# A change to a kernel

A Trainium2 kernel in raw Bass. Each change is traced through the code before it is run; then its result is given, and at the end why.

## The inputs

From the reference program:

~~~python
D_MODEL = 1024
BATCH = 1
SEQ = 256
DEPTH = 2
N_A_LAYERS = DEPTH // 2
N_B_LAYERS = DEPTH - N_A_LAYERS
N_DENSE = (DEPTH + 1) // 2
N_MOE = DEPTH // 2
RMS_EPS = 1e-6
A_HEADS = 4
A_INNER = D_MODEL
A_HEAD_DIM = A_INNER // A_HEADS
A_CONV = 4
A_CHUNK = 64
B_HEADS = 16
B_HEAD_DIM = D_MODEL // B_HEADS
B_KV_GROUPS = 4
B_REP = B_HEADS // B_KV_GROUPS
CMP_LEN = 32
CMP_STRIDE = 16
CMP_HIDDEN = 256
SEL_BLOCK = 64
SEL_TOPN = 16
WINDOW = 512
NSA_Q_BLOCK = 32
FORCED_SCORE = 1e4
FFN_DENSE = 2816
N_EXPERTS = 8
TOP_K = 2
FFN_EXPERT = 3584
FFN_TOKEN_BLOCK = 128
kernel_name = "yoco_mlstm_nsa_moe_block"
_drawn_inputs = setup_inputs
def setup_inputs(seed: int = 0) -> dict:
    key = jax.random.key(seed)
    ks = jax.random.split(key, 24)
    f32 = jnp.float32
    def nrm(k, shape, s):
        return jax.random.normal(k, shape, f32) * s
    D = D_MODEL
    HD = B_HEADS * B_HEAD_DIM
    GD = B_KV_GROUPS * B_HEAD_DIM
    i_bias = nrm(ks[4], (N_A_LAYERS, A_HEADS), 0.1)
    f_bias = jnp.linspace(3.0, 6.0, A_HEADS, dtype=f32)[None, :] + nrm(ks[5], (N_A_LAYERS, A_HEADS), 0.1)
    return {
        "x": nrm(ks[0], (BATCH, SEQ, D), 1.0),
        "norm_mix": 1.0 + nrm(ks[1], (DEPTH, D), 0.02),
        "norm_ffn": 1.0 + nrm(ks[2], (DEPTH, D), 0.02),
        "a_w_in": nrm(ks[3], (N_A_LAYERS, D, 4 * A_INNER + 2 * A_HEADS), D ** -0.5),
        "a_b_gate": jnp.concatenate([i_bias, f_bias], axis=-1),
        "a_conv": nrm(ks[6], (N_A_LAYERS, A_CONV, 2 * A_INNER), A_CONV ** -0.5),
        "a_norm_h": 1.0 + nrm(ks[7], (N_A_LAYERS, A_INNER), 0.02),
        "a_w_out": nrm(ks[8], (N_A_LAYERS, A_INNER, D), A_INNER ** -0.5),
        "norm_kv": 1.0 + nrm(ks[9], (D,), 0.02),
        "b_w_kv": nrm(ks[10], (D, 6 * GD), D ** -0.5),
        "b_cmp_pos": nrm(ks[11], (CMP_LEN, 2, B_HEAD_DIM), 0.02),
        "b_cmp_w1": nrm(ks[12], (2, CMP_LEN * B_HEAD_DIM, CMP_HIDDEN), (CMP_LEN * B_HEAD_DIM) ** -0.5),
        "b_cmp_w2": nrm(ks[13], (2, CMP_HIDDEN, B_HEAD_DIM), CMP_HIDDEN ** -0.5),
        "b_w_q": nrm(ks[14], (N_B_LAYERS, D, HD + 3 * B_HEADS), D ** -0.5),
        "b_b_gate": nrm(ks[15], (N_B_LAYERS, 3 * B_HEADS), 0.02),
        "b_w_out": nrm(ks[16], (N_B_LAYERS, HD, D), HD ** -0.5),
        "f_w_gu": nrm(ks[17], (N_DENSE, D, 2 * FFN_DENSE), D ** -0.5),
        "f_w_down": nrm(ks[18], (N_DENSE, FFN_DENSE, D), FFN_DENSE ** -0.5),
        "m_router": nrm(ks[19], (N_MOE, D, N_EXPERTS), D ** -0.5),
        "m_w_gu": nrm(ks[20], (N_MOE, N_EXPERTS, D, 2 * FFN_EXPERT), D ** -0.5),
        "m_w_down": nrm(ks[21], (N_MOE, N_EXPERTS, FFN_EXPERT, D), FFN_EXPERT ** -0.5),
        "norm_final": 1.0 + nrm(ks[22], (D,), 0.02),
    }
def setup_inputs(seed=0):
    import zlib
    import numpy as np
    out = dict(_drawn_inputs(seed))
    spreads = {}
    factors = {'norm_kv': 2.724, 'b_cmp_pos': 3.321, 'b_b_gate': 5.025, 'norm_final': 2.824}
    for name, (base, spread) in spreads.items():
        noise = np.random.default_rng([zlib.crc32(name.encode()), seed]).standard_normal(out[name].shape)
        drawn = base * np.exp(spread * noise) if base else spread * noise
        out[name] = __import__('jax').numpy.asarray(drawn.astype(out[name].dtype))
    for name, factor in factors.items():
        out[name] = (out[name] * factor).astype(out[name].dtype)
    return out
~~~

## The kernel

This version passes the check below. Parts that the changes do not touch are left out, as marked.

~~~python
import concourse.bass as bass
from concourse import mybir
from contextlib import ExitStack
P = 128
D, T = 1024, 256
NT, KD = T // P, D // P
HA, DA = 4, 256
HB, DB, G, R = 16, 64, 4, 4
NC_, CL, CS = 15, 32, 16
CH = 256
FD, NE, FE = 2816, 8, 3584
# ... lines 12 to 20 stand in the diff
UP_SLOTS, DOWN_SLOTS = 28, 14
JOB_SLOTS = UP_SLOTS + DOWN_SLOTS
PAIRS, PAIRS_MAX = NE // 2, NE // 2 + 4
CAP_B = 64
COLS = 2 * PAIRS_MAX + 2
XW = 2 * 16 * G * NC_ + 12
# ... lines 27 to 33 stand in the diff
C_BIF = C_CONV + 64
C_BG = C_BIF + 2
C_POS = C_BG + 48
# ... lines 37 to 40 left out
def trunk(nc, x, packed, wts, moe, norm_ffn1, norm_final, out):
# ... lines 42 to 46 left out
    def sb(name, shape, dt=F32, at=None):
        size = 4
        for n in shape[1:]:
            size *= n
        if at is None:
            at = edge[0]
            edge[0] = (at + size + 31) // 32 * 32
        return nc.alloc_sbuf_tensor_at(name, list(shape), dt, offset=at), at
    raw, raw_at = sb("raw", [P, RAW, SLOT])
    w_hi, _ = sb("w_hi", [P, SPLIT, SLOT], FR)
    w_lo, _ = sb("w_lo", [P, RAW, SLOT], FR, raw_at)
    xs, _ = sb("xs", [P, NT, D])
    xn, xn_at = sb("xn", [P, NT, D])
    ht_hi, ht_at = sb("ht_hi", [P, KD, T], FR)
    ht_lo, _ = sb("ht_lo", [P, KD, T], FR)
    at_hi, a0 = sb("at_hi", [P, 22 * T], FR)
    at_lo, _ = sb("at_lo", [P, 22 * T], FR)
    arena_end = edge[0]
    pk, pk_at = sb("pk", [P, C_END])
    ws_hi, _ = sb("ws_hi", [P, KD, WS + NE], FR)
    ws_lo, _ = sb("ws_lo", [P, KD, WS], FR)
    sg, sg_at = sb("sg", [P, NT, 512])
    av, _ = sb("av", [P, NT, 512])
    ident, ident_at = sb("ident", [P, P])
    tri_mask, _ = sb("tri_mask", [P, T])
    small, small_at = sb("small", [P, 512])
    sel_oh, _ = sb("sel_oh", [P, NT, P])
    slot_iota, _ = sb("slot_iota", [P, P])
    rows, _ = sb("rows", [4, 8, T], F32, sg_at)
    o = a0
    qk, _ = sb("qk", [P, 16, T], F32, o); o += 16 * T * 4
    va, _ = sb("va", [P, NT, HA, DA + 1], F32, o); o += NT * HA * (DA + 1) * 4
    og, _ = sb("og", [P, NT, D], F32, o); o += NT * D * 4
    wd, _ = sb("wd", [P, HA, 384], F32, o); o += HA * 384 * 4
    pd, _ = sb("pd", [P, 2, 384], F32, o); o += 2 * 384 * 4
    nsel, _ = sb("nsel", [4, HA, P], F32, o); o += HA * P * 4
    assert o <= arena_end
    o = a0
    kt, _ = sb("kt", [P, 2, G, T], F32, o); o += 2 * G * T * 4
    vv, _ = sb("vv", [P, NT, 2, G * DB], F32, o); o += NT * 2 * G * DB * 4
    qt, _ = sb("qt", [P, 8, T], F32, o); o += 8 * T * 4
    ct_at = o
    ct, _ = sb("ct", [P, 2, G, T], F32, o); o += 2 * G * T * 4
    xf_at = o
    xf, _ = sb("xf", [P, XW], F32, o); o += (XW * 4 + 31) // 32 * 32
    hidt, _ = sb("hidt", [P, 2, 2, G * NC_], F32, o); o += 4 * G * NC_ * 4
    vbd, _ = sb("vbd", [P, G, R * DB], F32, o); o += G * R * DB * 4
    dat, _ = sb("dat", [P, NT, T], F32, o); o += NT * T * 4
    att, _ = sb("att", [P, 2, 2, 32], F32, o); o += 128 * 4
    gat, _ = sb("gat", [P, NT, 48], F32, o); o += 96 * 4
# ... lines 97 to 106 stand in the diff
    pct, _ = sb("pct", [P, NT, 512], F32, xn_at)
    rows_b, _ = sb("rows_b", [P, 512], F32, xn_at)
    y_hi, _ = sb("y_hi", [P, D], FR, xn_at)
    y_lo, _ = sb("y_lo", [P, D], FR, xn_at + D * 4)
    y_b, _ = sb("y_b", [P, 512], F32, xn_at)
    g1b, _ = sb("g1b", [P, D], F32, sg_at)
    gfb, _ = sb("gfb", [P, D], F32, ht_at)
    dcb, dcb_at = sb("dcb", [P, NT, HB, NC_])
    cval, _ = sb("cval", [P, NT, NC_])
    q_scale, _ = sb("q_scale", [P, HB // 2])
    slope_row, _ = sb("slope_row", [P, HB], F32, dcb_at + 128)
    ones, _ = sb("ones", [P, P])
    tri1, _ = sb("tri1", [P, P])
    tri8, _ = sb("tri8", [P, NE, NE])
    hk_hi, hk_at = sb("hk_hi", [P, KD, T], FR)
    hk_lo, _ = sb("hk_lo", [P, KD, T], FR)
    more_at = (hk_at, pk_at - SLOT * 4)
    assert KD * T * 4 == SLOT * 4 and pk_at - SLOT * 4 == a0 + 22 * T * 4 + 28 * P * 4 and pk_at + SLOT * 4 <= sg_at
    more = [sb(f"more{i}", [P, 2, SLOT], F32, at)[0] for i, at in enumerate(more_at)]
    more_lo = [sb(f"more_lo{i}", [P, 2, SLOT], FR, at)[0] for i, at in enumerate(more_at)]
    at_b, _ = sb("at_b", [P, 28, CAP_B])
    selt, _ = sb("selt", [P, 2, 2 * P], FR, sg_at + 512 * 4)
    gcol, _ = sb("gcol", [P, 2])
    xb, _ = sb("xb", [P, KD, CAP_B], F32, ht_at + 4 * T * 4)
    iot, _ = sb("iot", [P, NE])
    tab, _ = sb("tab", [1, 32], I32)
    posj, _ = sb("posj", [P, NT, COLS])
    gatej, _ = sb("gatej", [P, NT, COLS])
    consts, _ = sb("consts", [P, 4])
    stats, _ = sb("stats", [P, 64])
    cmx, _ = sb("cmx", [P, 2, HB])
    kc, _ = sb("kc", [P, G, 48])
    big8, _ = sb("big8", [P, 2, NT * NE * NE], F32, dcb_at)
    lgt, _ = sb("lgt", [P, NT, P], F32, dcb_at)
    rt, _ = sb("rt", [P, 16, NT * NE])
    picks, _ = sb("picks", [P, 12, NE], F32, dcb_at)
    pwork, _ = sb("pwork", [P, NT, 8, NE], F32, dcb_at + 12 * NE * 4)
    sgb, _ = sb("sgb", [P, 2, 256], F32, ht_at + KD * T * 4 + 4 * T * 4)
    avb, _ = sb("avb", [P, 2, 256], F32, ht_at + KD * T * 4 + 6 * T * 4)
    assert edge[0] <= nc.sbuf_usable_end, edge[0]
    B = [ctx.enter_context(nc.psum_tensor(f"bank{i}", [P, 512], F32)) for i in range(8)]
    def sem(name):
        return ctx.enter_context(nc.semaphore(name))
# ... lines 150 to 160 left out
    s_y, s_xu = sem("y_ready"), sem("x_updated")
# ... lines 162 to 175 left out
    s_w2, s_kc = sem("compressed"), sem("compressed_copied")
    s_qc = sem("q_copied")
    s_ng, s_ngb, s_nge = sem("nsa_gates"), sem("nsa_gates_biased"), sem("nsa_gates_exp")
# ... lines 179 to 187 stand in the diff
    s_selm, s_rank, s_tab = sem("chosen"), sem("ranked"), sem("jobs_ready")
    s_sel, s_gs, s_sgc = sem("one_hot"), sem("places"), sem("places_copied")
    s_gt = sem("gathered_transposed")
# ... lines 191 to 197 left out
    FF0, DN0, KV0, W10, VV0, BO0, N0 = 20, 42, 53, 59, 65, 67, 71
# ... lines 199 to 241 left out
    for n in range(N_TABLE):
        b = buffer(n)
        before = newest.get(b)
# ... lines 245 to 254 left out
        step = load_count[n + 3 * ROUND] - load_count[n + 2 * ROUND]
# ... lines 256 to 269 left out
    def weights(buf, n, b):
        at = w_hi[:, hi_order(n) % SPLIT, :] if buf is w_hi else slot_raw(n) if buf is raw else slot_lo(n)
        return at.rearrange("p (a b) -> p a b", b=b)
    def head(n):
        return n // HB, n % HB
    def slope(h):
        return float(2.0 ** (-8.0 * (h + 1) / HB))
    def pair_banks(p):
        return (B[0], B[1]) if p % 2 else (B[2], B[3])
    def turn_bank(item):
        return B[4 + TURN_RING.index(item) % 2]
    def copied_turns(item):
# ... lines 282 to 292 stand in the diff
        return (B[4], B[5]) if h == HA - 1 else (B[6], B[7])
    def tile_ready(engine, sem_, c, t, n):
        if t == 0:
            engine.wait_ge(sem_, c + 1)
        else:
            engine.wait_ge(s_used, n + 1)
# ... lines 299 to 306 left out
    block = ctx.enter_context(nc.Block())
# ... lines 308 to 365 left out
    def _(pool):
        n = [0]
        g = nc.gpsimd
        def step(ins):
            n[0] += 1
            ins.then_inc(s_pc, 1)
            pool.wait_ge(s_pc, n[0])
        step(g.memset(ident[:], 0.0))
        step(g.affine_select(out=ident[:], in_=ident[:], compare_op=ALU.not_equal, fill=1.0, base=0,
                             pattern=[[-1, P]], channel_multiplier=1))
# ... lines 376 to 380 left out
        step(g.affine_select(out=nsel[:], in_=nsel[:], compare_op=ALU.not_equal, fill=-1.0, base=0,
                             pattern=[[-1, HA], [0, P]], channel_multiplier=1))
        step(g.memset(tri_mask[:], 0.0))
        step(g.affine_select(out=tri_mask[:, 0:P], in_=tri_mask[:, 0:P], compare_op=ALU.is_ge, fill=NEG,
                             base=0, pattern=[[1, P]], channel_multiplier=-1))
# ... lines 386 to 413 left out
        step(g.affine_select(out=tri1[:], in_=tri1[:], compare_op=ALU.is_gt, fill=0.0, base=0,
                             pattern=[[1, P]], channel_multiplier=-1))
        step(g.memset(tri8[:], 1.0))
        step(g.affine_select(out=tri8[:], in_=tri8[:], compare_op=ALU.is_gt, fill=0.0, base=0,
                             pattern=[[1, NE], [-1, NE]], channel_multiplier=0))
# ... lines 419 to 424 left out
        pool.wait_ge(s_xu, 8)
        for t in range(NT):
            step(g.iota(dat[:, t, :], [[-1, T]], base=t * P, channel_multiplier=1, allow_small_or_imprecise_dtypes=True))
            step(g.affine_select(out=dat[:, t, :], in_=dat[:, t, :], compare_op=ALU.is_ge, fill=-NEG,
                                 base=t * P, pattern=[[-1, T]], channel_multiplier=1))
        step(g.memset(xf[:, XW - 12:XW], 0.0))
        step(g.memset(kc[:], 0.0))
# ... lines 432 to 437 stand in the diff
        step(g.tensor_tensor(stats[:, 13:14], stats[:, 13:14], stats[:, 20:21], ALU.add))
        norm_tile(3, 1)
# ... lines 440 to 447 left out
    def _(act):
        a = nc.scalar.activation
        done = [0]
        def split_to(m):
            while done[0] <= min(m, N0 - 1 + TURN):
                n = done[0]
                if is_split(n):
                    act.wait_ge(landed[lander(n)], landing(0, n))
                    if n >= SPLIT:
                        act.wait_ge(s_used, hi_free(n))
                    a(w_hi[:, hi_order(n) % SPLIT, :], slot_raw(n), ACT.Copy).then_inc(s_hi, 1)
                done[0] += 1
        def square(i, t, updates=None, dst=xn):
            if updates is not None:
                act.wait_ge(s_xu, updates + 2 * (t + 1))
            else:
                act.wait_ge(s_x[t], 16)
            a(dst[:, t, :], xs[:, t, :], ACT.Square, accum_out=stats[:, 4 * i + t:4 * i + t + 1]).then_inc(s_sq, 1)
# ... lines 466 to 468 left out
        def tile_high(t, gain, base, banks, pairs=range(4)):
            for b in pairs:
                act.wait_ge(s_xt, base + 4 * t + b + 1)
                for k in (2 * b, 2 * b + 1):
                    ins = a(ht_hi[:, k, t * P:(t + 1) * P], B[banks[b]][:, (k % 2) * P:(k % 2 + 1) * P], ACT.Copy,
                            scale=pk[:, C_GAIN + 8 * gain + k:C_GAIN + 8 * gain + k + 1])
                ins.then_inc(s_hth, 1)
        def ht_high(p, gain, base, dst=ht_hi, banks=(0, 1, 2, 3)):
# ... lines 477 to 487 left out
        a(ws_hi[:, :, 0:WS], pk[:, C_WS:C_END].rearrange("p (k n) -> p k n", k=KD), ACT.Copy).then_inc(s_wshi, 1)
# ... lines 489 to 493 left out
        def em_rows():
# ... lines 495 to 497 left out
            a(small[:, 16:32], B[5][:, 0:16], ACT.Copy).then_inc(s_colc, 1)
# ... lines 499 to 515 left out
        for c in range(2):
            split_to(V0 + 2 * c + 1 + AHEAD)
            for t in range(NT):
                tile_ready(act, s_v, c, t, V0 + 2 * c + 1)
                a(va[:, t, 2 * c:2 * c + 2, 0:DA], B[2 + t - 2 * c][:, :].rearrange("p (h d) -> p h d", h=2),
                  ACT.Copy).then_inc(s_vc, 1)
# ... lines 522 to 555 left out
        def act_high(bank, dst, n):
            act.wait_ge(s_tp, n)
            a(dst, bank, ACT.Copy).then_inc(s_tph, 1)
# ... lines 559 to 579 left out
        for i in range(4):
# ... lines 581 to 584 left out
            if i < 2:
                a(ct[0:64, i, 0::2, :], lower, ACT.Copy).then_inc(s_kva, 1)
                a(ct[64:128, i, 0::2, 0:T - 1], lower[:, :, 1:T], ACT.Copy).then_inc(s_kva, 1)
            else:
                a(kt[0:64, i - 2, 0::2, :], lower, ACT.Copy).then_inc(s_kva, 1)
                a(kt[64:128, i - 2, 0::2, :], lower, ACT.Copy).then_inc(s_kva, 1)
# ... lines 591 to 602 left out
        a(sc[0:WS, 2, 0:T], B[2][0:WS, 0:T], ACT.Copy).then_inc(s_sfc, 1)
        q_copied(2)
        act.wait_ge(s_hidt, 1)
        a(hidt[:].rearrange("p c h n -> p h c n"),
          B[4][:, 0:2 * P].rearrange("p (h c n) -> p h c n", h=2, c=2)[:, :, :, 0:G * NC_], ACT.Copy).then_inc(s_hidc, 1)
        act.wait_ge(s_ngb, 2)
        a(gat[:].rearrange("p t n -> p (t n)"), gat[:].rearrange("p t n -> p (t n)"), ACT.Exp, scale=-1.0).then_inc(s_nge, 1)
        q_copied(3)
        act.wait_ge(s_w2, 1)
        for odd in range(2):
            rows_ = slice(64 * odd, 64 * odd + 64)
            a(kc[rows_, :, 32 * odd:32 * odd + NC_], B[5][rows_, 0:G * NC_].rearrange("p (g n) -> p g n", g=G),
              ACT.Copy).then_inc(s_kc, 1)
        split_to(BO0)
        def v_copied(t):
# ... lines 618 to 621 left out
            a(vv[:, t, :, :], B[7][:, :].rearrange("p (b d) -> p b d", b=2), ACT.Copy).then_inc(s_vvc, 1)
        def cmp_exp(t):
            act.wait_ge(s_cb, t + 1)
            a(pc[:, :, 0:NC_], pc[:, :, 0:NC_], ACT.Exp).then_inc(s_ce, 1)
        def cmp_copied(t):
            act.wait_ge(s_at, copied_turns(("c", t)))
            a(pct[:, t, :], turn_bank(("c", t))[:, :], ACT.Copy).then_inc(s_atc, 1)
        def head_exp(n):
# ... lines 630 to 695 stand in the diff
        split_to(N0 - 1 + TURN)
        def gathered_high(h, bank, a_job):
            act.wait_ge(s_gt, a_job * 2 + (h + 1))
            a(ht_hi[:, 2 * h:2 * h + 2, :].rearrange("p k (o t) -> p (k o) t", o=2),
              bank[:, :].rearrange("p (k t) -> p k t", k=4), ACT.Copy).then_inc(s_gah, 1)
        def rows_b_copied(bank, b_job):
            act.wait_ge(s_gab, b_job + 1)
            a(rows_b[:], bank[:, :], ACT.Copy).then_inc(s_grb, 1)
        def gathered_b(bank, b_job):
            act.wait_ge(s_gtb, b_job + 1)
            a(xb[:].rearrange("p (o k) t -> p o k t", o=2), bank[:, :].rearrange("p (k o t) -> p o k t", k=4, o=2),
              ACT.Copy).then_inc(s_gb, 1)
        def places_copied(job, k):
            act.wait_ge(s_gs, job + 1)
            a(gcol[:, k:k + 1], B[6][:, 2 * P:2 * P + 1], ACT.Copy).then_inc(s_gc, 1)
            a(selt[:, k, :], B[6][:, 0:2 * P], ACT.Copy).then_inc(s_sgc, 1)
# ... lines 712 to 714 left out
        def phase(i, first, up, up_plus, down, gather, gather_job):
# ... lines 716 to 718 left out
            def split(m):
                while nxt[0] <= min(m, length - 1 + (TURN if gather is not None else 0)):
                    n = first + nxt[0]
                    if is_split(n):
                        act.wait_ge(landed[lander(n)], landing(i, n))
                        act.wait_ge(s_used, hi_freed(i, n))
                        a(w_hi[:, hi_order(n) % SPLIT, :], slot_raw(n), ACT.Copy).then_inc(s_hi, 1)
                    nxt[0] += 1
            def used(m):
                act.wait_ge(s_used, i * (2 * JOB_SLOTS) + (first + m + 1))
            def high_a(c, plus):
                act.wait_ge(s_tp, (i + plus) * 7 + (11 + c + 1))
                a(at_hi[:, 4 * c * P:(4 * c + 4) * P], B[4 + c % 2][:, :], ACT.Copy).then_inc(s_tph, 1)
# ... lines 732 to 735 left out
            def turned_b(c):
                act.wait_ge(s_bt, i * 7 + (c + 1))
                src = B[4 + c % 2][:, 0:256].rearrange("p (b o t) -> p o b t", b=2, o=2)
                a(at_b[:, 4 * c:4 * c + 4, :].rearrange("p (o b) t -> p o b t", o=2), src, ACT.Copy).then_inc(s_bat, 1)
            for m in range(DOWN_SLOTS):
# ... lines 741 to 745 left out
                last = up_slot(c, h, 1, paired)
# ... lines 747 to 772 left out
            if down is not None:
                act.wait_ge(s_gc, i * 2 + (down + 1))
                if down == 0:
                    for h in range(2):
# ... lines 777 to 780 left out
                        a(y_hi[:, h * 512:(h + 1) * 512], B[2 + h][:, :], ACT.Copy, scale=gcol[:, 0:1]).then_inc(s_yh, 1)
                else:
                    used(length - 1)
                    a(y_b[:], B[0 if up is None else 2][:, :], ACT.Copy, scale=gcol[:, 1:2]).then_inc(s_yb, 1)
# ... lines 785 to 798 left out
        for n in range(4):
            t, half = divmod(n, 2)
            w = slice(half * 512, half * 512 + 512)
            act.wait_ge(s_xu, rounds * 8 + (17 + n))
# ... lines 803 to 805 left out
    def _(dve):
        v = nc.vector
        done, ch = [0], [0]
        def split_to(m):
            while done[0] <= min(m, N0 - 1 + TURN):
                n = done[0]
                if is_split(n):
                    dve.wait_ge(s_hi, splits_before(n) + 1)
                    v.tensor_tensor(slot_lo(n), slot_raw(n), w_hi[:, hi_order(n) % SPLIT, :].bitcast(F32),
                                    ALU.subtract).then_inc(s_lo, 1)
                done[0] += 1
        def step(ins):
            ch[0] += 1
            ins.then_inc(s_dc, 1)
            dve.wait_ge(s_dc, ch[0])
        def normed_tile(i, t):
            dve.wait_ge(s_rstd, NT * i + t + 1)
            v.tensor_scalar(xn[:, t, :], xs[:, t, :], stats[:, 4 * i + 2 + t:4 * i + 3 + t], None,
                            ALU.mult).then_inc(s_xn, 1)
# ... lines 825 to 827 left out
        def tile_low(p, t, gain, banks, pairs=range(4)):
            for b in pairs:
                dve.wait_ge(s_hth, 8 * p + 4 * t + b + 1)
                for k in (2 * b, 2 * b + 1):
                    dst = ht_lo[:, k, t * P:(t + 1) * P]
                    ins = v.scalar_tensor_tensor(dst, B[banks[b]][:, (k % 2) * P:(k % 2 + 1) * P],
                                                 pk[:, C_GAIN + 8 * gain + k:C_GAIN + 8 * gain + k + 1],
                                                 ht_hi[:, k, t * P:(t + 1) * P].bitcast(F32), ALU.mult, ALU.subtract)
                ins.then_inc(s_htl, 1)
# ... lines 837 to 843 left out
        def residual(stage, banks, last_slot, parts=range(4)):
            for n in parts:
                b = banks[n]
                t, half = divmod(n, 2)
                if n < 3:
                    dve.wait_ge(s_y, 3 * stage + n + 1)
                else:
                    dve.wait_ge(s_used, last_slot + 1)
                xv = xs[:, t, half * 512:(half + 1) * 512]
                v.tensor_tensor(xv, xv, B[b][:, :], ALU.add).then_inc(s_xu, 1)
        normed(0)
        dve.wait_ge(s_hi, 1)
        first = slice(0, SLOT // 2), slice(SLOT // 2, SLOT)
# ... lines 857 to 907 left out
        def weighted(h):
# ... lines 909 to 912 left out
            v.scalar_tensor_tensor(pd[:, h % 2, :], B[4 + h % 2][:, 0:384], DA ** -0.5, wd[:, h, :],
                                   ALU.mult, ALU.mult).then_inc(s_p, 1)
# ... lines 915 to 956 left out
        def dense_low(c):
            for b in range(2 if c < 5 else 1):
                dve.wait_ge(s_tph, 2 * c + b + 1)
                dst = slice((4 * c + 2 * b) * T, (4 * c + 2 * b + 2) * T)
                v.tensor_tensor(at_lo[:, dst], B[4 + b][:, :], at_hi[:, dst].bitcast(F32), ALU.subtract).then_inc(s_tpl, 1)
        for c in range(6):
# ... lines 963 to 968 left out
            for t in range(NT):
# ... lines 970 to 973 left out
                v.scalar_tensor_tensor(av[:, t, 0:width], B[2 + t][:, 0:width], stats[:, 6 + t:7 + t], sg[:, t, 0:width],
                                       ALU.mult, ALU.mult).then_inc(s_mul, 1)
# ... lines 976 to 981 left out
        def token_blocks():
            for c in range(2):
                dve.wait_ge(s_kva, 2 * c + 2)
                dve.wait_ge(s_kvd, 2 * c + 2)
                dst = xf[:, 960 * c:960 * c + 960].rearrange("p (j n) -> p j n", j=16)
# ... lines 987 to 1011 left out
        for n, col in enumerate((8, 36)):
            v.tensor_tensor(gat[:, :, 24 * n:24 * n + 24],
                            B[2][:, T:T + 2 * WS].rearrange("p (t n) -> p t n", t=2)[:, :, col:col + 24],
                            pk[:, C_BG + 24 * n:C_BG + 24 * n + 24].rearrange("p (o n) -> p o n", o=1)
                            .broadcast_to([P, 2, 24]), ALU.add).then_inc(s_ngb, 1)
# ... lines 1017 to 1021 left out
        def cmp_bias(t):
            dve.wait_ge(s_cs, t + 1)
            if t:
                dve.wait_ge(s_at, copied_turns(("c", 0)))
# ... lines 1026 to 1039 left out
        def cmp_probs(t):
# ... lines 1041 to 1045 left out
            v.tensor_tensor(p, p, cmx[:, 1, :].rearrange("p (h o) -> p h o", o=1).broadcast_to([P, HB, NC_]),
                            ALU.mult).then_inc(s_cp, 1)
        def head_bias(n):
            t, h = head(n)
            lk = P * (t + 1)
            dve.wait_ge(s_as, n + 1)
            if n >= SC:
# ... lines 1053 to 1125 stand in the diff
                pos = posj[:, t, j].rearrange("p (o n) -> p o n", o=1).broadcast_to([P, P // cap, cap])
                v.tensor_tensor(sel_oh[:, t, :].rearrange("p (o n) -> p o n", n=cap), iota, pos,
                                ALU.is_equal).then_inc(s_sel, 1)
# ... lines 1129 to 1144 left out
        v.tensor_tensor(r[1], L, r[4][:, :, 0:1].broadcast_to([P, NT, NE]), ALU.subtract).then_inc(s_le, 1)
# ... lines 1146 to 1179 left out
        def job_tables(part):
# ... lines 1181 to 1197 left out
            elif part == 3:
                v.tensor_scalar(large, order, 4.5, None, ALU.is_gt).then_inc(s_dc, 1)
                v.tensor_scalar(number, order, 2.0, -1.0, ALU.mult, ALU.add).then_inc(s_dc, 1)
# ... lines 1201 to 1244 left out
        for part in range(3):
# ... lines 1246 to 1249 left out
        for part in range(3, 6):
            job_tables(part)
        split_to(N0 - 1 + TURN)
        def phase(i, first, up, up_plus, down, gather, gather_job):
# ... lines 1254 to 1264 left out
            def low_a(c, plus):
                dve.wait_ge(s_tph, (i + plus) * 7 + (11 + c + 1))
                dst = slice(4 * c * P, (4 * c + 4) * P)
# ... lines 1268 to 1279 left out
            for m in range(DOWN_SLOTS):
# ... lines 1281 to 1283 left out
                last = up_slot(c, h, 1, paired)
# ... lines 1285 to 1342 left out
    def _(pe):
        mm = nc.tensor.matmul
# ... lines 1345 to 1364 left out
        def turned_x(t, stage, halves, banks):
            for h in halves:
                pe.wait_ge(s_xu, 4 * stage + 2 * t + h + 1)
                for k in range(4 * h, 4 * h + 4):
                    ins = nc.tensor.transpose(B[banks[k // 2]][:, (k % 2) * P:(k % 2 + 1) * P], xs[:, t, k * P:(k + 1) * P],
                                              ident[:])
                    if k % 2:
                        ins.then_inc(s_xt, 1)
# ... lines 1373 to 1381 left out
        def features(n, bank, fresh=None, hi=ht_hi, lo=ht_lo):
# ... lines 1383 to 1391 left out
        def wide(n, b, banks, kt0, nkt, first, last, sem_, hi=hth, lo=htl, fresh=None):
# ... lines 1393 to 1402 left out
        def down(n, banks, kt0, first, last, hi=hth, lo=htl, fresh=None):
# ... lines 1404 to 1415 left out
        def down_two(n, banks, kt0, first, last, turns, fresh=None):
# ... lines 1417 to 1435 left out
        def small_features(bank, fresh=None):
# ... lines 1437 to 1490 left out
        def numerator(h):
# ... lines 1492 to 1501 left out
            mm(n1[:, 0:DA + 1], p[:, T:384], va[:, 1, h, :], start=False, stop=True).then_inc(s_num, 1)
# ... lines 1503 to 1585 left out
        for half in range(2):
            for c in range(2):
                pe.wait_ge(landed[lander(W10 + 2 * half + c)], landing(0, W10 + 2 * half + c))
            for j in range(8):
                jj = 8 * half + j
                for c in range(2):
                    n = W10 + 2 * half + c
                    at = 960 * c + 60 * jj
# ... lines 1594 to 1601 left out
        small_tokens(B[2], sc[0:WS, 2, 0:T]).then_inc(s_ng, 1)
# ... lines 1603 to 1605 left out
        for hb in range(2):
            ins = nc.tensor.transpose(B[4][:, hb * P:(hb + 1) * P], hid[:, hb * P:(hb + 1) * P], ident[:])
# ... lines 1608 to 1610 left out
        def turn_free(item):
            at = TURN_RING.index(item) - 2
            if at >= 0:
# ... lines 1614 to 1621 stand in the diff
            t = head(2 * p)[0]
            lk = P * (t + 1)
            if p >= 2:
                pe.wait_ge(s_ab, 4 * (p - 1))
            for j in range(2):
                h = head(2 * p + j)[1]
                lo = 64 * j
                mm(pair_banks(p)[j][:, 0:2 * lk], qt[lo:lo + 64, h // 2, t * P:(t + 1) * P], kt[lo:lo + 64, :, h // R, 0:lk],
                   start=True, stop=True).then_inc(s_as, 1)
        def values(i, t, ks):
# ... lines 1632 to 1637 stand in the diff
            if ks[-1] == KD - 1:
                if t == 0:
                    if i == 1:
                        ins.then_inc(s_vt, 1)
                else:
                    ins.then_inc(s_used, 1)
# ... lines 1644 to 1649 left out
        def cmp_transposed(t):
            turn_free(("c", t))
            pe.wait_ge(s_cp, t + 1)
            for g in range(G):
                ins = nc.tensor.transpose(turn_bank(("c", t))[:, g * P:(g + 1) * P],
                                          pc[:, g * R:(g + 1) * R, :].rearrange("p h n -> p (h n)"), ident[:])
            ins.then_inc(s_at, 1)
# ... lines 1657 to 1699 stand in the diff
                          weights(w_hi, BO0 + n, 1024)[:, k, w], weights(w_lo, BO0 + n, 1024)[:, k, w],
                          first and k == 0, last and k == 1)
            return ins
# ... lines 1703 to 1710 stand in the diff
        pe.wait_ge(s_ngb, 2)
        pair_scores(0)
        pe.wait_ge(s_hidc, 1)
        w2 = pk[:, C_W2:C_W2 + 256].rearrange("p (c h d) -> p c h d", c=2, h=2)
        for top in (0, 64):
            for hb in range(2):
                mm(B[5][top:top + 64, 0:G * NC_], w2[:, 0, hb, :], hidt[:, 0, hb, :], start=hb == 0, stop=hb == 1)
        for g in range(G):
            for hb in range(2):
                ins = mm(B[6][0:NC_, g * DB:(g + 1) * DB], hidt[:, 1, hb, g * NC_:(g + 1) * NC_], w2[:, 1, hb, :],
# ... lines 1721 to 1723 left out
        pair_scores(1)
        values(0, 0, range(4))
        pe.wait_ge(s_kc, 2)
# ... lines 1727 to 1772 stand in the diff
                if half == 1:
                    ins.then_inc(s_used, 1)
                    if n == 2:
                        turned_x(1, 2, (0,), banks_x)
                elif n == 3:
                    ins.then_inc(s_y, 1)
# ... lines 1779 to 1785 stand in the diff
                ins.then_inc(s_lgt, 1)
        pe.wait_ge(s_wslo, 2)
        logits(0, range(0, 4))
        turned_x(1, 2, (1,), banks_x)
        logits(0, range(4, KD))
        logits(1, range(KD))
        for t in range(NT):
            pe.wait_ge(s_lgc, t + 1)
# ... lines 1794 to 1797 left out
        mm(B[1][:, 2 * NE:4 * NE], ones[:], rt[:, 5, :], start=True, stop=True).then_inc(s_rank, 1)
# ... lines 1799 to 1830 left out
        def gu(i, n, s, bank, kind):
            half = s % 2
            if kind == 0:
                wait_split(i, n)
                for k in range(4):
                    kk = 4 * half + k
                    block = slice((kk % 2) * P, (kk % 2) * P + P)
# ... lines 1838 to 1847 left out
        def down_part(i, n, d, kind, to=2):
            if kind == 0:
                wait_split(i, n)
                pe.wait_ge(s_tpl, i * 7 + (11 + d // 2 + 1))
                for half in range(2):
                    for k in range(2):
                        kk = 2 * d + k
                        block, w = slice(kk * P, (kk + 1) * P), slice(half * 512, half * 512 + 512)
# ... lines 1856 to 1859 left out
            else:
                wait_raw(i, n, to == 0 and d == DOWN_SLOTS - 1)
# ... lines 1862 to 1877 left out
        def phase(i, first, up, up_plus, down, gather_at, gather_job, following):
# ... lines 1879 to 1966 left out
            for n, b in enumerate(scatter_banks(gather_at is None)):
# ... lines 1968 to 1973 left out
                else:
                    own = slice(64 * half, 64 * half + 64)
# ... lines 1976 to 2037 left out
    for n, part in enumerate(parts):
# ... lines 2039 to 2041 left out
        for n, part in enumerate(gated(kp(f["m_w_gu"][0, e]), kp(f["m_w_down"][0, e]), FE)):
# ... lines 2043 to 2052 left out
~~~

## The check

Each version is built for the chip and then run in the instruction-level simulator with its race detector on. The run must end, and the outputs must be finite and agree with the reference within bounds. A version can fail by a data race, a semaphore race, a deadlock, NaN or inf, wrong values, a read of memory that it has not written, or a refusal by the build. The simulator fills memory that was never written with NaN and refuses most reads of bytes that still belong to an earlier tile.

## Change 1, to the kernel above

~~~diff
--- before.py
+++ after.py
@@ -12,9 +12,8 @@
 EPS = 1e-6
 NEG = -1e30
 HP = HB // 2
-TURN_RING = ([("s", 0), ("p", 0), ("c", 0), ("p", 1), ("p", 2), ("p", 3), ("s", 1), ("p", 4), ("p", 5), ("p", 6), ("c", 1), ("p", 7)]
-             + [("h", n) for n in range(HB, HB + 4)] + [("f", 0), ("f", 1)] + [("h", n) for n in range(HB + 4, 2 * HB)]
-             + [("f", 2), ("f", 3)])
+TURN_RING = ([("s", 0), ("p", 0), ("c", 0), ("p", 1), ("p", 2), ("s", 1), ("p", 3), ("p", 4), ("p", 5), ("c", 1), ("p", 6), ("p", 7)]
+             + [("h", n) for n in range(HB, 2 * HB)])
 SLOT = 2048
 RAW, EXTRA, SPLIT = 8, 4, 4
 RING = RAW + EXTRA
@@ -27,7 +26,7 @@
 XM = 64
 AHEAD = 3
 MOE_AHEAD = 5
-SC = 4
+SC = 6
 TURN = 4
 C_GAIN = 0
 C_CONV = C_GAIN + 56
@@ -97,10 +96,9 @@
     coef, _ = sb("coef", [P, 2, 32], F32, o); o += 64 * 4
     assert o <= arena_end, (o, arena_end)
     hid, _ = sb("hid", [P, CH], F32, small_at)
-    sc, _ = sb("sc", [P, SC, 512], F32, xf_at)
-    pt, _ = sb("pt", [P, 4, 4, P], F32, sg_at)
-    xo, _ = sb("xo", [P, NT, D], F32, ct_at)
-    scaled, _ = sb("scaled", [P, 2 * P], F32, xn_at + NT * 512 * 4)
+    sc, _ = sb("sc", [P, 4, 512], F32, xf_at)
+    sc_more, _ = sb("sc_more", [P, SC - 4, 512], F32, xn_at + NT * 512 * 4)
+    pt = [sb("pt_even", [P, 4, 2, 2, P], F32, sg_at)[0], sb("pt_odd", [P, 4, 2, 2, P], F32, ct_at)[0]]
     pc, _ = sb("pc", [P, HB, 32], F32, small_at)
     hg, _ = sb("hg", [P, NT, D], F32, a0 + 28 * P * 4)
     junk, _ = sb("junk", [P, NT, D], F32, a0)
@@ -179,9 +177,9 @@
     s_cs, s_cb, s_ce, s_cp = sem("cmp_scores"), sem("cmp_biased"), sem("cmp_exp"), sem("cmp_probs")
     s_as, s_ab, s_ae = sem("att_scores"), sem("att_biased"), sem("att_exp")
     s_vt, s_vvc = sem("values_of_tile"), sem("values_copied")
-    s_at, s_atc, s_av = sem("att_transposed"), sem("att_t_copied"), sem("att_pair_products")
-    s_ev, s_xo = sem("att_pair_read"), sem("att_pair_out")
-    s_aot, s_aoh, s_aol = sem("att_out_transposed"), sem("att_out_hi"), sem("att_out_lo")
+    s_cf, s_scd, s_scp = sem("coefficients_ready"), sem("second_branch_scaled"), sem("first_branch_scaled")
+    s_at, s_atc, s_av = sem("att_transposed"), sem("att_t_copied"), sem("att_group_products")
+    s_aoh, s_aol = sem("att_out_hi"), sem("att_out_lo")
     s_hgx = sem("gained")
     s_lg, s_le, s_lex = sem("logits"), sem("logits_shifted"), sem("logits_exp")
     s_lgt, s_lgc = sem("logits_turned"), sem("logits_copied")
@@ -282,11 +280,9 @@
         return len([i for i in TURN_RING[:TURN_RING.index(item) + 1] if i[0] in "pch"])
     def prob_turn(n):
         return ("p", n // 2) if n < HB else ("h", n)
-    def prob_place(n):
-        return (n // 2 if n < HB else HP + n - HB) % 4
-    OUT_BANKS = (7, 7, 2, 0)
-    def out_ready(engine, p):
-        engine.wait_ge(s_av, p + 1)
+    def probs(n):
+        return sc[:, n % SC, :] if n % SC < 4 else sc_more[:, n % SC - 4, :]
+    OUT_BANKS = (7, 2, 3, 0)
     def conv_bank(s, b):
         return B[s % 3][:, b * 256:b * 256 + 256] if s else B[6 + b][:, 0:256]
     def num_banks(h):
@@ -432,6 +428,10 @@
         g.memset(vbd[:], 0.0).then_inc(s_const, 1)
         pool.wait_ge(s_hidt, 1)
         g.memset(pc[:], 0.0).then_inc(s_const, 1)
+        for m in range(2 * HB):
+            part = probs(m)[:, 0:P * (head(m)[0] + 1)]
+            pool.wait_ge(s_cf, m // 2 + 1)
+            g.tensor_scalar(part, part, coef[:, 0, m:m + 1], None, ALU.mult).then_inc(s_scp, 1)
         norm_tile(3, 0)
         pool.wait_ge(s_sq, NT * 3 + 2)
         pool.wait_ge(s_sqh, 1)
@@ -630,66 +630,67 @@
             lk = P * (head(n)[0] + 1)
             for b in range(2):
                 act.wait_ge(s_ab, 2 * n + b + 1)
-                v = sc[:, n % SC, b * lk:(b + 1) * lk]
+                v = probs(n)[:, b * lk:(b + 1) * lk]
                 a(v, v, ACT.Exp, bias=att[:, 0, b, n:n + 1], scale=-1.0, accum_out=att[:, 1, b, n:n + 1]).then_inc(s_ae, 1)
         def turned_copied(n):
             item = prob_turn(n)
+            grp, pair, odd = n // R, n % R // 2, n % 2
             act.wait_ge(s_at, copied_turns(item))
-            before = n - 8 if n < HB else 2 * (n - HB + HP - 4) if n - HB < 4 else n - 4
-            if before >= 0:
-                out_ready(act, before // 2)
-            a(pt[:, prob_place(n), :, :], turn_bank(item)[:, :].rearrange("p (b q) -> p b q", b=4), ACT.Copy).then_inc(s_atc, 1)
-        def final_high(f):
-            t, half = divmod(f, 2)
-            act.wait_ge(s_aot, f + 1)
-            a(ht_hi[:, 4 * half:4 * half + 4, t * P:(t + 1) * P],
-              turn_bank(("f", f))[:, :].rearrange("p (k q) -> p k q", k=4), ACT.Copy).then_inc(s_aoh, 1)
+            if grp >= 2:
+                act.wait_ge(s_av, grp - 1)
+            if n < HB:
+                a(pt[grp % 2][:, 0:2, :, pair, :], turn_bank(item)[:, :].rearrange("p (o b q) -> p b o q", o=2, b=2),
+                  ACT.Copy).then_inc(s_atc, 1)
+            else:
+                a(pt[grp % 2][:, :, odd, pair, :], turn_bank(item)[:, :].rearrange("p (b q) -> p b q", b=4), ACT.Copy).then_inc(s_atc, 1)
+        def group_high(grp):
+            t, g = divmod(grp, G)
+            act.wait_ge(s_av, grp + 1)
+            a(ht_hi[:, 2 * g:2 * g + 2, t * P:(t + 1) * P],
+              B[6][:, 0:2 * P].rearrange("p (k q) -> p k q", k=2), ACT.Copy).then_inc(s_aoh, 1)
         head_exp(0)
         head_exp(1)
         for r in range(R):
             a(vbd[32 * r:32 * r + NC_, :, r * DB:(r + 1) * DB],
               B[6][0:NC_, 0:G * DB].rearrange("p (g d) -> p g d", g=G), ACT.Copy).then_inc(s_kc, 1)
-        for p in range(2 * HP):
+        for p in range(2 * HP + 1):
             if p + 1 < 2 * HP:
                 head_exp(2 * p + 2)
-            if p in (0, 5):
-                cmp_exp(p // 5)
-            turned_copied(2 * p + (p < HP))
+            if p in (0, 4):
+                cmp_exp(p // 4)
+            if p:
+                turned_copied(2 * p - 2 + (p <= HP))
             if p + 1 < 2 * HP:
                 head_exp(2 * p + 3)
-            if p >= HP:
-                turned_copied(2 * p + 1)
+            if p > HP:
+                turned_copied(2 * p - 1)
             if p == 0:
                 v_copied(0)
+            if p == 1:
                 cmp_copied(0)
-            if p == 2:
-                split_to(BO0 + 1)
             if p == 6:
                 cmp_copied(1)
             if p == 7:
                 v_copied(1)
-            if p == 9:
-                final_high(0)
-                final_high(1)
-            if p in (10, 12):
-                split_to(BO0 + 2 + (p - 10) // 2)
-        final_high(2)
-        final_high(3)
-        out_ready(act, 2 * HP - 1)
+            if p >= 3 and p % 2:
+                group_high((p - 3) // 2)
+            if p in (4, 6, 8):
+                split_to(BO0 + p // 2 - 1)
+        group_high(2 * G - 1)
         act.dma_start(g1b[:], norm_ffn1.partition_broadcast(P).rearrange("p a d -> p (a d)")).then_inc(s_g1b, 16)
         square(3, 0, 8)
         split_to(N0)
-        tile_high(0, 6, 24, (1, 3, 6, 7))
+        tile_high(0, 6, 24, (1, 7, 6, 2))
         split_to(N0 + 1)
-        tile_high(1, 6, 24, (4, 5, 2, 0), (0, 1))
+        tile_high(1, 6, 24, (4, 5, 3, 0), (0, 1))
         act.wait_ge(s_xu, 11)
         a(xn[:, 1, 0:512], xs[:, 1, 0:512], ACT.Square, accum_out=stats[:, 20:21]).then_inc(s_sqh, 1)
         act.wait_ge(s_xu, 12)
         a(xn[:, 1, 512:D], xs[:, 1, 512:D], ACT.Square, accum_out=stats[:, 13:14]).then_inc(s_sq, 1)
-        tile_high(1, 6, 24, (4, 5, 2, 0), (2, 3))
+        tile_high(1, 6, 24, (4, 5, 3, 0), (2, 3))
         for t in range(NT):
             act.wait_ge(s_lgt, t + 1)
-            a(lgt[0:2 * NE, t, :], B[1 + 2 * t][0:2 * NE, 0:P], ACT.Copy).then_inc(s_lgc, 1)
+            a(lgt[0:2 * NE, t, :], B[1 + 6 * t][0:2 * NE, 0:P], ACT.Copy).then_inc(s_lgc, 1)
         act.wait_ge(s_le, 1)
         a(rt[:, 2, :], rt[:, 1, :], ACT.Exp).then_inc(s_lex, 1)
         split_to(N0 + 2)
@@ -1053,73 +1054,59 @@
                 dve.wait_ge(s_at, copied_turns(prob_turn(n - SC)))
             for b in range(2):
                 part = slice(b * lk, (b + 1) * lk)
-                v.tensor_tensor_reduce(sc[:, n % SC, part], pair_banks(n // 2)[n % 2][:, part], dat[:, t, 0:lk], slope(h), -3.0 * NEG,
+                v.tensor_tensor_reduce(probs(n)[:, part], pair_banks(n // 2)[n % 2][:, part], dat[:, t, 0:lk], slope(h), -3.0 * NEG,
                                        ALU.add, ALU.min, att[:, 0, b, n:n + 1]).then_inc(s_ab, 1)
-        def pair_coefs(p):
+        def pair_scaled(p):
             n, (t, h) = 2 * p, head(2 * p)
+            lk = P * (t + 1)
             dve.wait_ge(s_ae, 4 * p + 4)
             step(v.reciprocal(coef[:, :, n:n + 2], att[:, 1, :, n:n + 2]))
-            step(v.tensor_tensor(coef[:, :, n:n + 2], coef[:, :, n:n + 2],
-                                 gat[:, t, 3 * h:3 * h + 6].rearrange("p (n b) -> p b n", b=3)[:, 1:3, :], ALU.mult))
-        def pair_out(p):
-            out_ready(dve, p)
-            t, h = head(2 * p)
-            bank = B[6]
-            if p:
-                dve.wait_ge(s_xo, p)
-            n, dst = 2 * p, xo[:, t, h * DB:(h + 2) * DB]
-            step(v.tensor_tensor(scaled[:].rearrange("p (b n d) -> p b n d", b=2, n=2),
-                                 bank[:, 0:2 * P].rearrange("p (b n d) -> p b n d", b=2, n=2),
-                                 coef[:, :, n:n + 2].rearrange("p b (n o) -> p b n o", o=1).broadcast_to([P, 2, 2, DB]), ALU.mult))
-            v.tensor_tensor(dst, scaled[:, 0:P], bank[:, 2 * P:3 * P], ALU.add).then_inc(s_ev, 1)
-            dve.wait_ge(s_ev, p + 1)
-            v.tensor_tensor(dst, dst, scaled[:, P:2 * P], ALU.add).then_inc(s_xo, 1)
-        def final_low(f):
-            t, half = divmod(f, 2)
-            dve.wait_ge(s_aoh, f + 1)
-            dst = (slice(0, P), slice(4 * half, 4 * half + 4), slice(t * P, (t + 1) * P))
-            v.tensor_tensor(ht_lo[dst], turn_bank(("f", f))[:, :].rearrange("p (k q) -> p k q", k=4), ht_hi[dst].bitcast(F32),
+            v.tensor_tensor(coef[:, :, n:n + 2], coef[:, :, n:n + 2],
+                            gat[:, t, 3 * h:3 * h + 6].rearrange("p (n b) -> p b n", b=3)[:, 1:3, :], ALU.mult).then_inc(s_cf, 1)
+            dve.wait_ge(s_cf, p + 1)
+            for m in (n, n + 1):
+                part = probs(m)[:, lk:2 * lk]
+                v.tensor_scalar(part, part, coef[:, 1, m:m + 1], None, ALU.mult).then_inc(s_scd, 1)
+        def group_low(grp):
+            t, g = divmod(grp, G)
+            dve.wait_ge(s_aoh, grp + 1)
+            dst = (slice(0, P), slice(2 * g, 2 * g + 2), slice(t * P, (t + 1) * P))
+            v.tensor_tensor(ht_lo[dst], B[6][:, 0:2 * P].rearrange("p (k q) -> p k q", k=2), ht_hi[dst].bitcast(F32),
                             ALU.subtract).then_inc(s_aol, 1)
         dve.wait_ge(s_const, 4)
         head_bias(0)
         head_bias(1)
         for p in range(2 * HP):
-            if p == 10:
-                final_low(0)
-                final_low(1)
-            if p == 2 * HP - 1:
-                residual(2, OUT_BANKS, N0 - 1, (0,))
             if p + 1 < 2 * HP:
                 head_bias(2 * p + 2)
                 head_bias(2 * p + 3)
             if p in (0, 4):
                 cmp_bias(p // 4)
-            pair_coefs(p)
-            if p in (0, 5):
+            pair_scaled(p)
+            if p in (1, 5):
                 cmp_sums(p // 5)
                 cmp_probs(p // 5)
-            if p:
-                pair_out(p - 1)
-            if p == 3:
-                split_to(BO0 + 1)
-            if p in (10, 12):
-                split_to(BO0 + 2 + (p - 10) // 2)
-        pair_out(2 * HP - 1)
-        final_low(2)
-        final_low(3)
+            if p >= 4 and p % 2 == 0:
+                group_low((p - 4) // 2)
+            if p in (5, 7, 9):
+                split_to(BO0 + (p - 3) // 2)
+            if p == 2 * HP - 1:
+                residual(2, OUT_BANKS, N0 - 1, (0,))
+        group_low(2 * G - 2)
+        group_low(2 * G - 1)
         def gained(t):
             dve.wait_ge(s_rstd, NT * 3 + t + 1)
             dve.wait_ge(s_g1b, 16)
             v.scalar_tensor_tensor(hg[:, t, :], xs[:, t, :], stats[:, 14 + t:15 + t], g1b[:], ALU.mult, ALU.mult).then_inc(s_hgx, 1)
         residual(2, OUT_BANKS, N0 - 1, (1,))
         split_to(N0)
-        tile_low(5, 0, 6, (1, 3, 6, 7))
+        tile_low(5, 0, 6, (1, 7, 6, 2))
         split_to(N0 + 1)
         residual(2, OUT_BANKS, N0 - 1, (2,))
         gained(0)
-        tile_low(5, 1, 6, (4, 5, 2, 0), (0, 1))
+        tile_low(5, 1, 6, (4, 5, 3, 0), (0, 1))
         residual(2, OUT_BANKS, N0 - 1, (3,))
-        tile_low(5, 1, 6, (4, 5, 2, 0), (2, 3))
+        tile_low(5, 1, 6, (4, 5, 3, 0), (2, 3))
         def one_hot(j, cap=P):
             for t in range(NT):
                 iota = slot_iota[:, 0:cap].rearrange("p (o n) -> p o n", o=1).broadcast_to([P, P // cap, cap])
@@ -1614,8 +1601,6 @@
                 kind, n = before = TURN_RING[at]
                 if kind == "s":
                     pe.wait_ge(s_cb, n + 1)
-                elif kind == "f":
-                    pe.wait_ge(s_aol, n + 1)
                 else:
                     pe.wait_ge(s_atc, copied_turns(before))
         def pair_scores(p):
@@ -1632,6 +1617,8 @@
             n = VV0 + i
             if ks[0] == 0:
                 wait_slot(n)
+                if t:
+                    pe.wait_ge(s_vvc, 1)
             for k in ks:
                 ins = mm3(B[7][:, i * 256:(i + 1) * 256], hk_hi[:, k, t * P:(t + 1) * P], hk_lo[:, k, t * P:(t + 1) * P],
                           weights(w_hi, n, 256)[:, k, :], weights(w_lo, n, 256)[:, k, :], k == 0, k == KD - 1)
@@ -1657,43 +1644,37 @@
         def probs_turned(n):
             item = prob_turn(n)
             turn_free(item)
-            pe.wait_ge(s_ae, 2 * (n + 1))
+            pe.wait_ge(s_scd, n + 1)
+            pe.wait_ge(s_scp, n + 1)
             heads = (n - 1, n) if n < HB else (n,)
             blocks = 2 * (head(n)[0] + 1)
             for j, m in enumerate(heads):
                 for b in range(blocks):
                     at = (j * blocks + b) * P
-                    ins = nc.tensor.transpose(turn_bank(item)[:, at:at + P], sc[:, m % SC, b * P:(b + 1) * P], ident[:])
+                    ins = nc.tensor.transpose(turn_bank(item)[:, at:at + P], probs(m)[:, b * P:(b + 1) * P], ident[:])
             ins.then_inc(s_at, 1)
-        def pair_products(p):
-            t, h = head(2 * p)
-            g, first, bank = h // R, h % R, B[6]
+        def group_products(grp):
+            t, g = divmod(grp, G)
             pe.wait_ge(s_vvc, t + 1)
             pe.wait_ge(s_kc, 6)
-            if p:
-                pe.wait_ge(s_ev, p)
-            pe.wait_ge(s_atc, max(copied_turns(prob_turn(2 * p + 1)), copied_turns(("c", t))))
-            for j in range(2):
-                n = 2 * p + j
-                for b in range(2):
-                    for k in range(t + 1):
-                        block = (j if t == 0 else 0) * 2 + b * (t + 1) + k
-                        mm(bank[:, b * P + j * DB:b * P + (j + 1) * DB], pt[:, prob_place(n), block, :],
-                           vv[:, k, b, g * DB:(g + 1) * DB], start=k == 0, stop=k == t)
-            own = slice(32 * first, 32 * first + 64)
-            mm(bank[:, 2 * P:3 * P], pct[own, t, g * P:(g + 1) * P], vbd[own, g, first * DB:(first + 2) * DB],
-               start=True, stop=True).then_inc(s_av, 1)
-        def final_turned(f):
-            t, half = divmod(f, 2)
-            turn_free(("f", f))
-            pe.wait_ge(s_xo, HP * (t + 1))
-            for k in range(4):
-                ins = nc.tensor.transpose(turn_bank(("f", f))[:, k * P:(k + 1) * P], xo[:, t, (4 * half + k) * P:(4 * half + k + 1) * P],
-                                          ident[:])
-            ins.then_inc(s_aot, 1)
+            if grp:
+                pe.wait_ge(s_aol, grp)
+            pe.wait_ge(s_atc, max(copied_turns(prob_turn(R * grp + R - 1)), copied_turns(("c", t))))
+            for pair in range(2):
+                own = slice(64 * pair, 64 * pair + 64)
+                mm(B[6][:, pair * P:(pair + 1) * P], vbd[own, g, pair * P:(pair + 1) * P], pct[own, t, g * P:(g + 1) * P],
+                   start=True, stop=False)
+            last = 2 * t + 1
+            for b in range(2):
+                for k in range(t + 1):
+                    block = b * (t + 1) + k
+                    for odd in range(2):
+                        ins = mm(B[6][64 * odd:64 * odd + 64, 0:2 * P], vv[:, k, b, g * DB:(g + 1) * DB],
+                                 pt[grp % 2][:, block, odd, :, :].rearrange("p a q -> p (a q)"), start=False, stop=block == last)
+            ins.then_inc(s_av, 1)
         def out_part(t, half, n, ks, first, last):
             wait_slot(BO0 + n)
-            pe.wait_ge(s_aol, 2 * t + n // 2 + 1)
+            pe.wait_ge(s_aol, G * t + n + 1)
             w = slice(half * 512, half * 512 + 512)
             for k in ks:
                 ins = mm3(B[OUT_BANKS[2 * t + half]][:, :], hth(2 * n + k, t), htl(2 * n + k, t),
@@ -1703,8 +1684,10 @@
         def first_tile_out(parts):
             for i in parts:
                 half, n, k = i // 8, i // 2 % 4, i % 2
+                if i == 0:
+                    pe.wait_ge(s_vvc, 2)
                 if i == 8:
-                    pe.wait_ge(s_xu, 9)
+                    pe.wait_ge(s_ab, 4 * (2 * HP - 1))
                 ins = out_part(0, half, n, (k,), n == 0, n == 3)
                 if i % 8 == 7:
                     ins.then_inc(s_y, 1)
@@ -1727,46 +1710,39 @@
         cmp_scores(0)
         values(0, 0, range(4, KD))
         late_values = [(i, k) for i in range(2) for k in range(KD)]
-        for p in range(HP):
-            pair_scores(p + 2)
-            if p >= 2:
-                for i, k in late_values[3 * (p - 2):3 * (p - 1) if p < HP - 1 else None]:
-                    values(i, 1, (k,))
-            if p:
-                pair_products(p - 1)
-            probs_turned(2 * p + 1)
+        for p in range(2 * HP + 1):
+            if p + 2 < 2 * HP:
+                pair_scores(p + 2)
             if p == 0:
                 values(1, 0, range(KD))
+            if 2 <= p < HP:
+                for i, k in late_values[3 * (p - 2):3 * (p - 1)]:
+                    values(i, 1, (k,))
+            if p >= 10:
+                first_tile_out((2 * p - 20,))
+            if p:
+                if p > HP:
+                    probs_turned(2 * p - 2)
+                probs_turned(2 * p - 1)
+            if p == 1:
                 cmp_transposed(0)
             if p == 3:
                 cmp_scores(1)
             if p == 6:
                 cmp_transposed(1)
-        for p in range(HP, 2 * HP):
-            if p + 2 < 2 * HP:
-                pair_scores(p + 2)
-            if p >= 11:
-                first_tile_out((2 * p - 22,))
-            pair_products(p - 1)
-            if p >= 11:
-                first_tile_out((2 * p - 21,))
-            probs_turned(2 * p)
-            probs_turned(2 * p + 1)
-            if p == 9:
-                final_turned(0)
-                final_turned(1)
-        first_tile_out((10, 11))
-        pair_products(2 * HP - 1)
-        first_tile_out(range(12, 16))
-        final_turned(2)
-        final_turned(3)
+            if p >= 10:
+                first_tile_out((2 * p - 19,))
+            if p >= 3 and p % 2:
+                group_products((p - 3) // 2)
+        first_tile_out((14, 15))
+        group_products(2 * G - 1)
         for n in range(2):
             for half in range(2):
                 ins = out_part(1, half, n, range(2), n == 0, False)
             ins.then_inc(s_used, 1)
             if n == 0:
-                turned_x(0, 2, (0, 1), (1, 3, 6, 7))
-        banks_x = (4, 5, 2, 0)
+                turned_x(0, 2, (0, 1), (1, 7, 6, 2))
+        banks_x = (4, 5, 3, 0)
         for half in range(2):
             for n in (2, 3):
                 ins = out_part(1, half, n, range(2), False, n == 3)
@@ -1779,7 +1755,7 @@
         def logits(t, ks):
             for k in ks:
                 fresh_tile(5, t, k)
-                to = B[1 + 2 * t][0:2 * NE, 0:P]
+                to = B[1 + 6 * t][0:2 * NE, 0:P]
                 mm(to, ws_hi[:, k, 64:64 + 2 * NE], hth(k, t), start=k == 0, stop=False)
                 ins = mm(to, ws_hi[:, k, 64:64 + 2 * NE], htl(k, t), start=False, stop=k == KD - 1)
             if ks[-1] == KD - 1:
~~~

### Trace

1. Inventory, in diff order.
- `TURN_RING`: reordered, "f" items gone. `SC` 4 to 6.
- Buffers: `sc` keeps four slots and `sc_more` adds two at `xn_at + 4096`. `pt` becomes two 8192-byte buffers at `sg_at` and `ct_at`. `xo` and `scaled` go.
- Semaphores: `s_cf`, `s_scd`, `s_scp` are new; `s_ev`, `s_xo`, `s_aot` go. `OUT_BANKS` becomes (7, 2, 3, 0).
- Pool: 32 in-place scalings of branch 0.
- ACT: `turned_copied` fills `pt`, `group_high` reads B[6].
- DVE: `pair_scaled`, `group_low`, moved splits and residual.
- PE: `group_products` accumulates three branches in B[6][:, 0:256]; output parts, late values, x turns (1,7,6,2)/(4,5,3,0) and logits bank B[7] move.

2. Space. `pt_odd` takes 4·2·2·128·4 = 8192 bytes, and `ct` has 2·4·256·4 = 8192. `pt_even` covers `sg` plus `av`, 4096 each. `sc_more` is 4096 bytes, bytes 4096 to 8191 of `xn`; `pct` holds bytes 0 to 4095. No overlap.

3. Does the PE order equal the ring? PE: `cmp_scores(0)`; p=1 turns ("p",0), then ("c",0); p=2 ("p",1); p=3 ("p",2), then s1; p=4, 5, 6 turn ("p",3), ("p",4), ("p",5), then c1; p=7 and 8 the last two pairs; p=9 heads 16, 17; p=16 heads 30, 31. The ring lists the same. ACT copies in that order too: `turned_copied(1)`, `cmp_copied(0)`, `turned_copied(3)`, and at p=6 `turned_copied(11)`, `cmp_copied(1)`. The counts of `s_at` and `s_atc` hold.

4. Is a probability slot reused early? `head_bias(6)` waits `copied_turns(prob_turn(0))`, the turn that read slot 0. Head 16 waits on ("p",5), which read heads 10 and 11. Slot 4 is first written by `head_bias(4)` at DVE p=1. Pool and DVE scale disjoint column halves after `s_ae >= 4p+4` and `s_cf`. PE waits `s_scd >= n+1` and `s_scp >= n+1`; for n=1 both are 2, so both heads of the pair are scaled. GpSimd touches SBUF only.

5. Can the loops lock? PE p=1 needs `s_cp` 1, from `cmp_probs(0)` at DVE p=1, which needs scores of pair 2, issued at PE p=0. ("p",4) at PE p=5 needs `s_cb` 2 from DVE p=4, whose `head_bias(10)` needs ("p",2), PE p=3. `group_low(0)` at DVE p=4 needs `group_high(0)` at ACT p=3 and the products at PE p=3. `residual` part 0 at DVE p=15 needs `s_y` 7, raised at i=7 in PE p=13; that part needs `s_aol` 4, from DVE p=10. The hi slot for BO0+2 frees when `values(0, 1)` ends, PE p=4, and ACT asks at p=6. No cycle among the printed lines.

6. Are banks free when reused? B[7]: `if i == 0: pe.wait_ge(s_vvc, 2)`. B[2]: at i=8, p=14, the wait is `s_ab` 60, so pair 14 has left B[2] and B[3]. B[0] for the last part follows pair 15, whose scaling PE has waited for. `turned_x(0, ..., (1, 7, 6, 2))` writes B[1], B[7] after `s_xu` 9 and B[6], B[2] after `s_xu` 10; DVE issues `group_low(7)` before that second residual and its queue is strict FIFO. `s_av` 8 precedes `square(3, 0, 8)` and the `g1b` DMA, so `pct` and `pt_even` are finished with.

7. Layout of `pt`. Turn columns for tile 0 are (odd, branch, q), rearranged to `p b o q`, matching `pt[..][:, 0:2, :, pair, :]`. For tile 1 four blocks go to `pt[..][:, :, odd, pair, :]`, index `b * (t + 1) + k`. The right operand is 2·128 = 256 columns; the left `vv` gives 64 output partitions at 64·odd. Feature chunk 2g+pair then holds both heads. The compressed rows `own` = 64·pair match `vbd` rows 32r and columns 64r. Reuse of `pt`: group 2 waits `s_av` 1, group 0 done. The arithmetic intended is right.

8. Does the accumulation start correctly? For grp 0 the first instruction is `mm(B[6][:, 0:128], vbd[0:64, ...], pct[0:64, ...], start=True, stop=False)`. The second is `mm(B[6][:, 128:256], ..., start=True, stop=False)`. Both groups are open in one bank and the same four quadrants. The Trainium skill's PSUM page says that a first matmul clears the written bits of the whole 2 KiB bank on every quadrant it writes, not only of its own columns. After the second, data in columns 0:128 is intact, but its bits are clear; bits of 128:256 are set.

9. The next matmul is block 0, odd 0, on `B[6][0:64, 0:2 * P]` with `start=False`. Columns 0:128 have clear bits, so it overwrites the compressed product; columns 128:256 add. Odd 1 does the same on partitions 64:128. Block 1 then adds everywhere. So pair 0 = branches 1+2 only, pair 1 = all three. Could stale bits save it? No: the pair-1 start clears them in every group. Does any line between restore the bits? None stands between the `for pair` loop and the `for b` loop. The removed `pair_products` kept each start/stop chain complete before the next chain in its bank, so it never met this.

10. Size: this repeats for all 8 groups, two heads each, so 8 of 16 heads in every tile lose the compressed branch. `pc` carries that branch already weighted. Its loss is an O(1) share of those heads' output where compressed blocks exist, and goes through `b_w_out` into the residual, the router and the final output. Everything remains finite, as the overwritten columns receive real data.

11. A second concern in the same place: pair 0 uses SBUF rows 0:64 and pair 1 rows 64:128, two row tiles writing one bank × quadrant back to back. The same PSUM page describes that as a collision on silicon. Whether the simulator's race detector flags two TensorE writes at disjoint columns is not shown. The removed code ran K=64 products on alternating halves of rows too, with full-height products between them.

12. Weighing. Ring order, slot reuse, bank reuse and waits close on printed lines. The written-bit clearing in `group_products` occurs on every schedule and needs no timing; the row-tile collision is possible but uncertain as a detector report. The forecast is finite but wrong output, from the compressed product of pair 0 being overwritten in each group.

Verdict before the run: it gives wrong values (chance of passing: 21 in 100).

### Result

The version failed with a data race.

~~~text
PsumBankConflict: PSUM bank conflict (core 0): PE WRITE(bank6) and the earlier PE WRITE(bank6) both use PSUM bank 6, partitions 0-31, and nothing orders them: the earlier instruction is PE instruction #2247 and engine PE is only synchronized with PE instructions through #2223. PSUM collision: two Tensor Engine matmuls from different row tiles (stationary operands at SBUF partitions 0 and 64, tiling mode 64x128) write the same PSUM bank quadrant (partitions 0-127 and 0-127) without ordering. The PE array runs different row tiles of one tiling mode concurrently; on trn2 this is NRT error 1004 (PSUM_COLLISION) at 4 or more fp32 columns per matmul and silently wrong sums at 1-2 columns.
Prior Instruction I-8311 :  PE Matmult wait:S[att_t_copied]>=3 out=[dt.float32@bank6_set:[[512, 128], [1, 128]]] in=[dt.float32@pct_94_set:[[1024, 64], [1, 128]], dt.float32@vbd_81_set:[[1024, 64], [1, 128]]] start_tensor_calc=True stop_tensor_calc=False tile_size=(64, 128) tile_position=(0, 0) 
Current Instruction I-8312 :  PE Matmult out=[dt.float32@bank6_set+128:[[512, 128], [1, 128]]] in=[dt.float32@pct_94_set+65536:[[1024, 64], [1, 128]], dt.float32@vbd_81_set+65664:[[1024, 64], [1, 128]]] start_tensor_calc=True stop_tensor_calc=False tile_size=(64, 128) tile_position=(64, 0) 
~~~

## Trying a fix

Step 11 found this: I-8311 and I-8312 are group 0's `pct`/`vbd` products, at row tiles 0 and 64 of bank 6. The repair must remove the row tiles, and also cure steps 8 and 9's cleared bits; full-height products, issued after the 256-column ones, do both.

~~~diff
--- before.py
+++ after.py
@@ -1661,15 +1661,13 @@
                 pe.wait_ge(s_aol, grp)
             pe.wait_ge(s_atc, max(copied_turns(prob_turn(R * grp + R - 1)), copied_turns(("c", t))))
-            for pair in range(2):
-                own = slice(64 * pair, 64 * pair + 64)
-                mm(B[6][:, pair * P:(pair + 1) * P], vbd[own, g, pair * P:(pair + 1) * P], pct[own, t, g * P:(g + 1) * P],
-                   start=True, stop=False)
-            last = 2 * t + 1
             for b in range(2):
                 for k in range(t + 1):
                     block = b * (t + 1) + k
                     for odd in range(2):
-                        ins = mm(B[6][64 * odd:64 * odd + 64, 0:2 * P], vv[:, k, b, g * DB:(g + 1) * DB],
-                                 pt[grp % 2][:, block, odd, :, :].rearrange("p a q -> p (a q)"), start=False, stop=block == last)
+                        mm(B[6][64 * odd:64 * odd + 64, 0:2 * P], vv[:, k, b, g * DB:(g + 1) * DB],
+                           pt[grp % 2][:, block, odd, :, :].rearrange("p a q -> p (a q)"), start=block == 0, stop=False)
+            for pair in range(2):
+                ins = mm(B[6][:, pair * P:(pair + 1) * P], vbd[:, g, pair * P:(pair + 1) * P], pct[:, t, g * P:(g + 1) * P],
+                         start=False, stop=True)
             ins.then_inc(s_av, 1)
         def out_part(t, half, n, ks, first, last):
~~~

Every product of `group_products` in bank 6 now contracts 128 rows, so no two row tiles meet. Block 0 starts all 256 columns on each 64-partition half, in separate quadrants; everything later adds. The extra rows add zero: `vbd` is zero off its diagonal blocks, and `pc`'s padding was cleared. `s_av` still rides the last product. The remaining risk is a second fault among left-out lines that follow the moved banks. Chance of passing: 73 in 100.

The patched version stopped with an error in the simulator.

~~~text
RuntimeError: I-8316: start=False matmul into bank6 outside an open accumulation group in that PSUM bank (none started, already stopped, or the data belongs to another group): missing start=True?
~~~

### A second try, on top of the first

The first try's cause held: the row-tile conflict no longer shows, but the patch fell short in a stop flag. Counting from I-8311, where group 0 began in the earlier message, tile 0 issues two 256-column products for block 0, two for block 1, then the compressed product for pair 0 as I-8315 and for pair 1 as I-8316. I-8315 joined the group without complaint, but carried `stop=True`, and that closed the group in bank 6 although it names columns 0:128 only. I-8316, with `start=False` into 128:256, then came after the stop: the message's case "already stopped". A repair can stop once, on the group's last product. A start on I-8316 would instead discard branches 1 and 2 of pair 1.

~~~diff
--- before.py
+++ after.py
@@ -1669,5 +1669,5 @@
             for pair in range(2):
                 ins = mm(B[6][:, pair * P:(pair + 1) * P], vbd[:, g, pair * P:(pair + 1) * P], pct[:, t, g * P:(g + 1) * P],
-                         start=False, stop=True)
+                         start=False, stop=pair == 1)
             ins.then_inc(s_av, 1)
         def out_part(t, half, n, ks, first, last):
~~~

Pair 0 now leaves the group open, pair 1 adds and closes it on all four quadrants, and `s_av` follows that product. Arithmetic is unchanged: a stop flag alters no data. The risk left is a read of columns 0:128 being held unfinished, though I-8315's stop reached beyond its own columns, so pair 1's should too. A fault later in the run, in moved banks or buffers, could still show. Chance of passing: 77 in 100.

The patched version passed the check.

The run confirms the whole kernel in the simulator; it was not run on a chip. The patch cures the fault by removing both row tiles without added waits. It gives up only the concurrent half-height products; three-branch accumulation stays. The first try says that the repair "must remove the row tiles", which is stricter than the rule: a semaphore wait between the two half-height products, or a bank for each, would also have answered the collision, and a wait alone would have left the cleared bits of steps 8 and 9.

## Why change 1 failed

The deciding rule stands in the first message and on the Trainium skill's PSUM page: row tiles of one tiling mode may run concurrently, so software must order their writes to one bank × quadrant. Disjoint columns do not help. Before the change, `pair_products` issued one half-height product per call, and `pe.wait_ge(s_ev, p)` held the next call until DVE had read the bank.

The runs showed a second fault, in the first patch: for these products the simulator takes `start=False` only while their group is open, and a stop ends the group beyond the columns of the product that carries it. The stop belongs on the group's last product. On trn2 the same page gives the last-matmul flag no observable effect, so this rule is the simulator's.

A chip would be harmed by the row tiles: error 1004 at 4 or more columns, and these have 128. Not run on a chip.

The trace in hindsight. Step 11 reached the real fault: "two row tiles writing one bank × quadrant back to back". It left the detector's view open, and step 12 went wrong by ranking the collision below wrong values. The check's list of failures includes a data race, and the result reports the bank conflict under that heading. The printed slices of 64 rows, 128 columns and no wait between them were enough. The pair is also met first, at the second matmul of group 0, before any output can be compared.

Step 11 compared with the removed `pair_products` but named only the full-height products between its K=64 ones, and left out the `s_ev` wait. The kept `pair_scores` issues its two halves back to back, and what protects them is `pair_banks(p)[j]`, a different bank for each.

Steps 8 and 9 hold by the PSUM page's rule: pair 1's start clears pair 0's bits. No run shows the resulting values. The patched version does not have that fault: block 0 starts each 64-partition half over all 256 columns, and the later products use `start=False`.

To carry over. When a change puts several matmuls of fewer than 128 contraction rows into one PSUM bank, compare the start partitions of their SBUF operands: different row tiles of one tiling mode that write one bank × quadrant with only the queue's order between them are a collision even at disjoint columns. Then check separately that no later `start=True` clears the bits of a sum still open there, and, for the simulator, that the stop stands on the last product of the group.
